# A change to a kernel

A Trainium2 kernel in raw Bass. Each change is traced through the code before it is run; then its result is given, and at the end why.

## The inputs

From the reference program:

~~~python
D_MODEL = 1024
BATCH = 1
SEQ = 256
DEPTH = 2
DEC_BATCH = 8
DEC_SEQ = 1
PAST_LEN = 1024
PAGE_SIZE = 128
N_A_LAYERS = DEPTH // 2
N_B_LAYERS = DEPTH - N_A_LAYERS
CHUNK = 128
D_A = D_MODEL
A_GROUPS = 8
A_GROUP_DIM = D_A // A_GROUPS
N_HEADS = 8
HEAD_DIM = D_MODEL // (2 * N_HEADS)
V_DIM = 2 * HEAD_DIM
ROT_DIM = HEAD_DIM // 4
ROPE_THETA = 500000.0
Q_BLOCK = 128
N_EXPERTS = 16
N_EXPERT_GROUPS = 4
EXPERTS_PER_GROUP = N_EXPERTS // N_EXPERT_GROUPS
TOP_K = 2
D_EXPERT = 512
DEEPNORM_ALPHA = (2 * DEPTH) ** 0.25
DEEPNORM_BETA = (8 * DEPTH) ** -0.25
LN_EPS = 1e-5
kernel_name = 'yoco_gmlp_diffattn_moe_step'
~~~

The reference program's inputs, by name, type and shape:

~~~text
x_prompt: float32 [1, 256, 1024]
x_sample: float32 [8, 1, 1024]
cache_k: float32 [80, 128, 8, 2, 64]
cache_v: float32 [80, 128, 8, 128]
page_table: int32 [8, 8]
c_prompt: float32 [1, 1024]
c_sample: float32 [8, 1024]
ada_w: float32 [2, 1024, 6144]
ada_b: float32 [2, 6144]
ln_g: float32 [2, 2, 1024]
ln_b: float32 [2, 2, 1024]
a_w_in: float32 [1, 1024, 2048]
a_ln_g: float32 [1, 1024]
a_ln_b: float32 [1, 1024]
a_w_s: float32 [1, 8, 128, 128]
a_b_s: float32 [1, 8, 128]
a_w_out: float32 [1, 1024, 1024]
kv_w_k: float32 [1024, 1024]
kv_w_v: float32 [1024, 1024]
b_w_q: float32 [1, 1024, 1024]
b_lam_q1: float32 [1, 64]
b_lam_k1: float32 [1, 64]
b_lam_q2: float32 [1, 64]
b_lam_k2: float32 [1, 64]
b_subln_g: float32 [1, 128]
b_w_o: float32 [1, 1024, 1024]
router_w: float32 [1024, 16]
router_bias: float32 [16]
moe_w_gate: float32 [2, 16, 1024, 512]
moe_w_up: float32 [2, 16, 1024, 512]
moe_w_down: float32 [2, 16, 512, 1024]
~~~

## The kernel

This version passes the check below. Parts that the changes do not touch are left out, as marked.

~~~python
import math
from contextlib import ExitStack, contextmanager
import numpy as np
import concourse.bass as bass
from concourse import mybir
F32 = mybir.dt.float32
I32 = mybir.dt.int32
ALU = mybir.AluOpType
ACT = mybir.ActivationFunctionType
AX = mybir.AxisListType
P = 128
D = 1024
C = D // P
TP = 256
NB = 8
T = TP + NB
DEPTH = 2
NE = 16
EG = 4
FE = 512
FB = FE // P
H = 8
HD = 64
# ... lines 24 to 27 left out
ROT = HD // 4
ALPHA = (2 * DEPTH) ** 0.25
EPS = 1e-5
LAM_INIT = 0.8 - 0.6 * math.exp(-0.3 * 1)
NEG = -1e30
# ... lines 33 to 41 stand in the diff
    k[:, K_ID:K_ID + P] = np.eye(P)
    half = ROT // 2
    for c in range(2):
        for i in range(half):
            a, b = c * HD + i, c * HD + half + i
# ... lines 47 to 64 stand in the diff
        self.sem, self.n, self.turn = sem, 0, None
    def add(self, k=1):
        self.n += k
        return self.value()
    def value(self, back=0):
        v = self.n - back
        return v if self.turn is None else self.turn + v
@contextmanager
def turns(eng, count, per):
    before = {t: t.n for t in per}
# ... lines 75 to 80 left out
        t.turn = None
        t.n = before[t] + k * count
def build(nc, a, o):
    with ExitStack() as ctx:
        def sb(name, shape, dt=F32):
            return ctx.enter_context(nc.sbuf_tensor(name, shape, dt))
        def sem(name):
            return ctx.enter_context(nc.semaphore(name))
        wring = sb("wring", [P, SLOTS, TILE])
        kst = sb("kst", [P, K_N])
# ... lines 91 to 99 stand in the diff
        wsT = sb("wsT", [P, 8, P])
        bsb = sb("bsb", [P, 8, P])
        ws00 = sb("ws00", [P, 8])
        rw = sb("rw", [P, C, NE])
# ... lines 104 to 112 stand in the diff
        lgT = sb("lgT", [NE, T])
        lg = sb("lg", [P, 3, NE])
        score = sb("score", [P, 3, NE])
        sel = sb("sel", [P, 3, NE])
        top = [sb(f"top{i}", [P, 3, NE]) for i in range(2)]
# ... lines 118 to 133 stand in the diff
        mrow = mrows[0:NR, :].rearrange("p (b n) -> p b n", b=2)
        psc = mrows[:, :].rearrange("p (j c s) -> p j c s", j=2, c=2)
# ... lines 136 to 139 left out
        smx = lamx[:, 2:4, :].rearrange("p a d -> p (a d)")
        wnew = lamx[:, 2, :].rearrange("p (b h) -> p b h", b=NB)
# ... lines 142 to 149 stand in the diff
        sS, sE = tokB[:, 0, :], tokB[:, 1, :]
        ksm = ws[:, :, :].rearrange("p g n -> p (g n)")
        osb = bsb[:, :, :].rearrange("p g n -> p (g n)")
        qtok = wsT[:, :, :].rearrange("p g n -> p (g n)")
        pj = [ctx.enter_context(nc.psum_tensor(f"pj{i}", [P, 512], F32)) for i in range(NBANK)]
        tb = [ctx.enter_context(nc.psum_tensor(f"tb{i}", [P, 512], F32)) for i in range(2)]
        st = [ctx.enter_context(nc.psum_tensor(f"st{i}", [P, T], F32)) for i in range(2)]
# ... lines 157 to 159 left out
        stored = {n: sem(f"{n}_stored") for n in ("cv", "kp", "ks", "vp", "vs", "yp", "ys")}
        pool_own = sem("pool_own")
        ws_masked = sem("ws_masked")
        c_silu = sem("c_silu")
        pj_done, pj_evac = sem("pj_done"), sem("pj_evac")
        tb_done, tb_evac = sem("tb_done"), sem("tb_evac")
        st_done = sem("st_done")
        dve_own = sem("dve_own")
        op_ready = sem("op_ready")
        act_in = sem("act_in")
# ... lines 170 to 176 stand in the diff
        @block.tensor
        def _(pe):
            g, b, sd = Tally(pj_done), Tally(tb_done), Tally(st_done)
            op, an, sqn = Tally(op_ready), Tally(a_ready), Tally(sq_ready)
            loads = [0] * SLOTS
            banks = [0]
            def loaded(s, k=1, turn=0):
                loads[s] += 16 * k
                pe.wait_ge(slot_in[s], turn + loads[s])
            def operand():
                pe.wait_ge(op_ready, op.add())
            def squares():
                pe.wait_ge(sq_ready, sqn.add())
            def group(rows, n, pairs):
# ... lines 191 to 199 left out
            def small(parts):
                if b.n >= 2:
                    pe.wait_ge(tb_evac, b.value(1))
                bank = tb[b.n % 2]
                for (rows, c0, n), fn in parts:
                    m = fn(bank[0:rows, c0:c0 + n])
                m.then_inc(tb_done, 1)
                b.add()
            def emptied():
                pe.wait_ge(tb_evac, b.value())
            def tr(src, rows=P):
                return lambda dst: pe.transpose(dst, src, ident[0:rows, 0:rows])
            def mm(lhsT, rhs, start=True, stop=True):
                return lambda dst: pe.matmul(dst, lhsT, rhs, start=start, stop=stop)
            def project(s, src, turn=0):
                loaded(s, turn=turn)
                w = wring[:, s, :].rearrange("p (k n) -> p k n", n=512)
                for f in range(4):
# ... lines 218 to 224 stand in the diff
            def norm(src):
                stat(src, 0)
                squares()
                stat(sqT, 1)
            def to_tokens(src):
                for q in range(2):
                    small([((NB, c * P, P), tr(src[:, 4 * q + c, TP:T])) for c in range(4)])
                for j in range(2):
                    for q in range(2):
                        small([((P, c * P, P), tr(src[:, 4 * q + c, j * P:(j + 1) * P])) for c in range(4)])
# ... lines 235 to 281 left out
            def moe(l):
                operand()
# ... lines 284 to 316 stand in the diff
            operand()
            for s in (0, 1, 3, 4):
# ... lines 319 to 407 left out
        def _(sp):
# ... lines 409 to 412 left out
            def load(s, src, groups, n=512):
                if free[s]:
                    sp.wait_ge(*free[s])
                sp.dma_start(slot(s, n), src).then_inc(slot_in[s], 16)
                done[0] += groups
                free[s] = (pj_done, done[0])
# ... lines 419 to 428 left out
            sp.dma_start(vrow[V_SUB:V_SUB + 1, :], a["b_subln_g"]).then_inc(rows_in, 16)
            sp.dma_start(arow, a["ada_b"].rearrange("l (c p) -> (l c) p", p=P)).then_inc(rows_in, 16)
            sp.dma_start(tokB[:], a["x_prompt"][0].rearrange("(j p) d -> p j d", p=P)).then_inc(x_in, 16)
            sp.dma_start(tokA[0:NB, 2, :], a["x_sample"].rearrange("b t d -> (b t) d")).then_inc(x_in, 16)
            for n in range(12):
                load(n % SLOTS, columns("ada_w", n, 0), 1)
            for n in range(4):
# ... lines 436 to 471 stand in the diff
            for s, n in ((3, 0), (4, 1)):
                load(s, columns("kv_w_v", n), 4)
# ... lines 474 to 503 left out
            for n in range(2):
                sp.wait_ge(pj_done, spread + 3 * (7 + n))
                sp.dma_start(slot(4 + n), columns("b_w_o", n, 0)).then_inc(slot_in[4 + n], 16)
            values = at["values"]
# ... lines 508 to 510 left out
                        pages(vals, t * 2 + (2 + seq), k, 2 * seq + k, pj_done, t * 4 + (values + 2 * (seq + 1)))
            free[0] = free[1] = (pj_done, values + 14)
# ... lines 513 to 519 stand in the diff
            sp.dma_start(o["y_sample"].rearrange("b t d -> (b t) d"), tokA[0:NB, 2, :]).then_inc(stored["ys"], 16)
            for n in stored:
                sp.wait_ge(stored[n], 16)
        @block.gpsimd
        def _(pool):
            pool.dma_start(ptab[:], a["page_table"].rearrange("(o b) n -> o (b n)", o=1)).then_inc(table_in, 16)
            pool.dma_start(ws[:], a["a_w_s"][0].rearrange("g i j -> i g j")).then_inc(small_in, 16)
            pool.dma_start(bsb[:], a["a_b_s"].to_broadcast([P, 8, P])).then_inc(small_in, 16)
# ... lines 528 to 530 left out
            pool.dma_start(rbias[:], a["router_bias"].rearrange("(o e) -> o e", o=1).to_broadcast([P, NE])).then_inc(small_in, 16)
# ... lines 532 to 560 stand in the diff
            sd = Tally(st_done)
            def square(src):
                act.wait_ge(act_in, inp.add())
                act.activation(sqT[:], src, ACT.Square).then_inc(sq_ready, 1)
# ... lines 565 to 571 stand in the diff
                evac(mrow[:, n % 2, :], rows=NR, n=512)
            act.wait_ge(rows_in, 16 * 8)
            act.activation(crow, crow, ACT.Silu).then_inc(c_silu, 1)
# ... lines 575 to 578 left out
            act.wait_ge(pool_own, 1)
            norm(zT)
            for f in range(C):
                evac(yT[:, f, :])
# ... lines 583 to 615 stand in the diff
                evac(abT[:, f, :])
# ... lines 617 to 621 left out
            for s in range(NB):
# ... lines 623 to 632 stand in the diff
                    act.wait_ge(act_in, inp.add())
                    act.activation(pex[:, j, 0, 0:n], psc[:, j, 0, 0:n], ACT.Exp, bias=pst[:, j, 0:1],
                                   accum_out=pst[:, j, 2:3]).then_inc(act_out, 1)
                    act.activation(pex[:, j, 1, 0:n], psc[:, j, 1, 0:n], ACT.Exp, bias=pst[:, j, 1:2],
                                   accum_out=pst[:, j, 3:4]).then_inc(act_out, 1)
                if h:
                    act.wait_ge(tb_done, at[f"rows{h - 1}"])
# ... lines 640 to 643 left out
            act.activation(yT[:], yT[:], ACT.Sqrt).then_inc(act_out, 1)
# ... lines 645 to 649 left out
            assert g.n == at["end"]
# ... lines 651 to 657 stand in the diff
                dve.wait_ge(dve_own, own.add())
            def last_empty():
                dve.wait_ge(tb_evac, tbe.value())
            def batch():
                dve.wait_ge(tb_done, tbe.value() + 1)
                return tb[tbe.n % 2]
            def empty(ins):
                ins.then_inc(tb_evac, 1)
                tbe.add()
            def ready(ins):
                ins.then_inc(op_ready, 1)
                dve.wait_ge(op_ready, op.add())
            def ask(ins):
                ins.then_inc(act_in, 1)
                inp.add()
            def answered(n=1):
                dve.wait_ge(act_out, out.add(n))
            def mod_rows(l, n):
                bank = batch()[:, 0:64].rearrange("p (c r) -> p c r", r=16)[:, :, 0:NR]
                plus = 1.0 if (n // 2) % 3 else 0.0
                bias = adabT[:, 48 * l + 4 * n:48 * l + 4 * n + 4].unsqueeze(2).to_broadcast([P, 4, NR])
# ... lines 679 to 685 left out
            def residual(gate, groups):
                link(dve.tensor_scalar(xT[:], xT[:], ALPHA, None, ALU.mult))
                if groups:
                    dve.wait_ge(pj_evac, groups)
                for c in range(C):
                    dve.scalar_tensor_tensor(yT[:, c, 0:TP], yT[:, c, 0:TP], mT[:, gate + c, 0:1], xT[:, c, 0:TP],
                                             ALU.mult, ALU.add)
                link(dve.tensor_tensor(yT[:, :, TP:T], yT[:, :, TP:T], mT[:, gate:gate + C, 1:NR], ALU.mult))
                ready(dve.tensor_tensor(yT[:, :, TP:T], yT[:, :, TP:T], xT[:, :, TP:T], ALU.add))
            def across(x):
# ... lines 696 to 702 stand in the diff
                link(dve.tensor_tensor(src, src, across(rs[:]), ALU.mult))
# ... lines 704 to 707 left out
            def tokens(sample, prompt):
                for q in range(2):
                    empty(dve.tensor_copy(sample[0:NB, q * 512:(q + 1) * 512], batch()[0:NB, :]))
# ... lines 711 to 716 stand in the diff
            empty(dve.tensor_copy(adabT[:], bank[:, P:P + 96]))
# ... lines 718 to 744 left out
            def reduce(dst, src, op):
                link(dve.tensor_reduce(dst, src, AX.X, op))
            def first_max(dst, src, keys, shape):
                reduce(one[:], src, ALU.max)
                link(dve.tensor_tensor(dst, src, one[:].to_broadcast(shape), ALU.is_equal))
                link(dve.tensor_tensor(dst, dst, keys, ALU.mult))
# ... lines 751 to 756 stand in the diff
                bank = batch()[:, 0:3 * NE].rearrange("p (j e) -> p j e", e=NE)
# ... lines 758 to 760 left out
                full = [P, 3, NE]
# ... lines 762 to 781 left out
                keys = kidx[:].unsqueeze(1).to_broadcast(full)
# ... lines 783 to 832 stand in the diff
                last_empty()
# ... lines 834 to 838 left out
            for q in range(2):
# ... lines 840 to 846 stand in the diff
            ask(dve.tensor_reduce(lams[0:1, 0:2].unsqueeze(2), lv[:, :, 0, :], AX.X, ALU.add))
# ... lines 848 to 875 left out
            m3 = smx.rearrange("p (b x) -> p b x", b=NB)
# ... lines 877 to 903 stand in the diff
                    bank = batch()
# ... lines 905 to 945 left out
def kernel(**inputs):
    import concourse.bacc as bacc
    from concourse.bass_utils import run_bass_kernel_spmd
# ... lines 949 to 954 stand in the diff
    build(nc, ins, outs)
    r = run_bass_kernel_spmd(nc, [arrays], core_ids=[0])
    return tuple(r.results[0][f"out_{n}"] for n, _ in _OUTS)
~~~

## The check

Each version is built for the chip and then run in the instruction-level simulator with its race detector on. The run must end, and the outputs must be finite and agree with the reference within bounds. A version can fail by a data race, a semaphore race, a deadlock, NaN or inf, wrong values, a read of memory that it has not written, or a refusal by the build. The simulator fills memory that was never written with NaN and refuses most reads of bytes that still belong to an earlier tile.

## Change 1, to the kernel above

~~~diff
--- before.py
+++ after.py
@@ -33,9 +33,15 @@
 SLOTS = 6
 TILE = 4096
 NBANK = 4
+TOP = 2
+SLOT_N = TOP * T
+SPAN = P
+PACK = SLOT_N + SPAN
+NK = -(-SLOT_N // P)
+LAST = SLOT_N - (NK - 1) * P
 NR = 1 + NB
-K_ID, K_ROT, K_ONE, K_MEAN, K_MASK, K_COS, K_SIN = 0, 128, 256, 384, 512, 768, 768 + T
-K_N = 768 + 2 * T
+K_ID, K_ROT, K_ONE, K_TRI, K_MASK, K_IOTA, K_PART = 0, 128, 256, 384, 512, 768, 768 + T
+K_N = 768 + T + 5
 V_LNG, V_LNB, V_AG, V_AB, V_SUB, V_N = 0, 32, 64, 72, 80, 81
 def constants():
     k = np.zeros((P, K_N), np.float32)
@@ -47,18 +53,24 @@
             k[b, K_ROT + a] = -1.0
             k[a, K_ROT + b] = 1.0
     k[:, K_ONE:K_ONE + P] = 1.0
-    k[:, K_MEAN:K_MEAN + P] = 1.0 / D
+    k[:, K_TRI:K_TRI + P] = np.arange(P)[:, None] < np.arange(P)[None, :]
+    k[:, K_IOTA:K_IOTA + T] = np.arange(T)
     k[:, K_MASK + P:K_MASK + 2 * P] = np.where(
         np.arange(P)[:, None] >= np.arange(P)[None, :], 0.0, NEG)
+    k[:, K_PART:K_PART + 5] = np.arange(P)[:, None] + P * np.arange(5)[None, :]
+    return k
+def rotary():
+    k = np.zeros((P, 2, T), np.float32)
+    half = ROT // 2
     inv = 1.0 / (np.float32(500000.0) ** (np.arange(0, ROT, 2, dtype=np.float32) / ROT))
     pos = np.concatenate([np.arange(TP), np.full(NB, PAST)]).astype(np.float32)
     ang = (pos[None, :] * inv.astype(np.float32)[:, None]).astype(np.float32)
-    k[:, K_COS:K_COS + T] = 1.0
+    k[:, 0] = 1.0
     for c in range(2):
         for r in range(2):
             a = c * HD + r * half
-            k[a:a + half, K_COS:K_COS + T] = np.cos(ang)
-            k[a:a + half, K_SIN:K_SIN + T] = np.sin(ang)
+            k[a:a + half, 0] = np.cos(ang)
+            k[a:a + half, 1] = np.sin(ang)
     return k
 class Tally:
     def __init__(self, sem):
@@ -91,9 +103,8 @@
         xT = sb("xT", [P, C, T])
         hT = sb("hT", [P, C, T])
         yT = sb("yT", [P, C, T])
-        sqT = sb("sqT", [P, C, T])
-        abT = sb("abT", [P, 2 * C, T])
-        cqT = sb("cqT", [P, C, T])
+        reg1 = sb("reg1", [P, C * PACK])
+        reg2 = sb("reg2", [P, C * PACK])
         tokA = sb("tokA", [P, 3, D])
         tokB = sb("tokB", [P, 2, D])
         ws = sb("ws", [P, 8, P])
@@ -104,9 +115,7 @@
         rbias = sb("rbias", [P, NE])
         vT = sb("vecT", [P, V_N])
         adabT = sb("adabT", [P, 96])
-        crows = sb("crows", [P, D])
         cT = sb("cT", [P, C, NR])
-        mrows = sb("mrows", [P, D])
         mT = sb("mT", [P, 48, NR])
         rs = sb("rs", [P, T])
         epsc = sb("epsc", [P, 1])
@@ -118,16 +127,40 @@
         key = sb("key", [P, 3, NE])
         pair = [sb(f"pair{i}", [P, 3, EG]) for i in range(4)]
         one = sb("one", [P, 3, 1])
+        stack = sb("stack", [P, 3, 4, NE])
+        sg = sb("sg", [P, 3, 6])
+        ncol = sb("ncol", [NE, 1])
+        pos = sb("pos", [P, 3, NE])
+        nrow = sb("nrow", [P, 2 * NE])
+        lim = sb("lim", [P, 2, NE])
+        starts = sb("starts", [1, 3 * NE + 1], I32)
+        startf = sb("startf", [1, 3 * NE + 1])
         kidx = sb("kidx", [P, NE])
-        kint = sb("kint", [P, NE], I32)
         ptab = sb("ptab", [1, NB * NPG], I32)
         lamx = sb("lamx", [P, 4, HD])
         lams = sb("lams", [1, 5])
         nlam = sb("nlam", [P, 1])
         subg = sb("subg", [P, 1])
         pst = sb("pst", [P, 2, 6])
-        snew = sb("snew", [P, NB, 16])
         scol = sb("scol", [P, 1])
+        abT = reg1[:, 0:2 * C * T].rearrange("p (c t) -> p c t", t=T)
+        crows = reg1[:, 2 * C * T:C * PACK]
+        cqT = reg2[:, 0:C * T].rearrange("p (c t) -> p c t", t=T)
+        sqT = reg2[:, C * T:2 * C * T].rearrange("p (c t) -> p c t", t=T)
+        mrows = reg2[:, 2 * C * T:C * PACK]
+        xg = reg1[:, :].rearrange("p (c n) -> p c n", n=PACK)
+        yg = reg2[:, :].rearrange("p (c n) -> p c n", n=PACK)
+        yr = reg1[:, 0:NK * D].rearrange("p (k n) -> p k n", n=D)
+        pick = yT[:, :, :].rearrange("p c t -> p (c t)")[:, 0:3 * SLOT_N].rearrange("p (j n) -> p j n", n=SLOT_N)
+        put = hT[:, :, :].rearrange("p c t -> p (c t)")[:, 0:NK * T].rearrange("p (k t) -> p k t", t=T)
+        piece = hT[:, :, :].rearrange("p c t -> p (c t)")[:, 0:2048].rearrange("p (b k n) -> p b k n", b=2, n=P)
+        flatB = tokB[:, :, :].rearrange("p b n -> p (b n)")
+        aT = flatB[:, 0:1024].rearrange("p (b f n) -> p b f n", b=2, n=P)
+        upT = flatB[:, 1024:1536].rearrange("p (f n) -> p f n", n=P)
+        sgB = flatB[:, 0:4 * T].rearrange("p (i t) -> p i t", t=T)
+        xe = tokA[:, 0:2, :].rearrange("p b (c n) -> p b c n", n=P)
+        cos, sin = flatB[:, 0:T], flatB[:, T:2 * T]
+        snew = stack[:, :, :, :].rearrange("p j i e -> p (j i) e")[:, 0:NB, :]
         vrow = tokA[0:V_N, 0, 0:P]
         arow = tokA[0:96, 0, P:2 * P]
         crow = crows[0:NR, :]
@@ -142,8 +175,6 @@
         srow = lamv[0:1, 0:2, :].rearrange("o a d -> o (a d)")
         uT = abT[:, 0:C, :]
         zT = abT[:, C:2 * C, :]
-        aT = cqT[:, :, :].rearrange("p (b f) t -> p b f t", b=2)
-        upT = tokB[:, :, :].rearrange("p b n -> p (b n)")[:, 0:FB * T].rearrange("p (f t) -> p f t", f=FB)
         ident = kst[:, K_ID:K_ID + P]
         qbc = yT[:, :, :].rearrange("p c t -> p (c t)")[:, 0:2 * D].rearrange("p (b n) -> p b n", b=2)
         prod = sqT[:, :, :].rearrange("p c t -> p (c t)")[:, 0:2 * D]
@@ -170,7 +201,11 @@
         act_out = sem("act_out")
         sq_ready = sem("sq_ready")
         a_ready = sem("a_ready")
-        acc_done = sem("acc_done")
+        xe_ready = sem("xe_ready")
+        yg_clear = sem("yg_clear")
+        rotary_in = sem("rotary_in")
+        routed = sem("routed")
+        more = [{n: sem(f"more{l}_{n}") for n in ("x", "piece", "done", "silu", "evac", "mask")} for l in range(DEPTH)]
         keys_used = sem("keys_used")
         at = {}
         block = ctx.enter_context(nc.Block())
@@ -218,7 +253,7 @@
                     group(P, T, [(w[:, k, f * P:(f + 1) * P], src[:, k, :]) for k in range(C)])
             def stat(src, which):
                 for k in range(C):
-                    m = pe.matmul(st[which][:, :], kst[:, K_MEAN:K_MEAN + P], src[:, k, :],
+                    m = pe.matmul(st[which][:, :], kst[:, K_ONE:K_ONE + P], src[:, k, :],
                                   start=(k == 0), stop=(k == C - 1))
                 m.then_inc(st_done, 1)
                 sd.add()
@@ -284,33 +319,105 @@
                 small([((NE, 0, T), mm(rw[:, k, :], hT[:, k, :], k == 0, k == C - 1)) for k in range(C)])
                 emptied()
                 small([((n, NE * j, NE), tr(lgT[:, j * P:j * P + n], NE)) for j, n in enumerate((P, P, NB))])
+                at[f"router{l}"] = b.n
+                to_tokens(hT)
                 operand()
-                small([((NE, P * j, n), tr(lg[0:n, j, :], n)) for j, n in enumerate((P, P, NB))])
+                tiles = (P, P, NB)
+                small([((NE, 0, 1), mm(key[0:n, j, :], kst[0:n, K_ONE:K_ONE + 1], j == 0, j == 2))
+                       for j, n in enumerate(tiles)])
                 emptied()
-                for e in range(NE):
-                    small([((P, 0, T), mm(ident[0:NE, e:e + 1].to_broadcast([NE, P]), lgT[:]))])
+                count = ncol[:, 0:1].to_broadcast([NE, P])
+                below = kst[0:NE, K_TRI:K_TRI + NE]
+                parts = []
+                for j, n in enumerate(tiles):
+                    at_j = (n, NE * j, NE)
+                    parts.append((at_j, mm(ncol[:, 0:1].to_broadcast([NE, n]), below, True, False)))
+                    for i in range(j):
+                        parts.append((at_j, mm(kst[:, K_ONE:K_ONE + n], key[:, i, :], False, False)))
+                    parts.append((at_j, mm(kst[0:n, K_TRI:K_TRI + n], key[0:n, j, :], False, True)))
+                parts.append(((P, 3 * NE, NE), mm(count, ident[0:NE, 0:NE])))
+                parts.append(((P, 4 * NE, NE), mm(count, below)))
+                small(parts)
+                operand()
+                for c in range(C):
+                    for half in range(2):
+                        group(P, T, [(tokA[0:n, j, c * P:(c + 1) * P], pick[0:n, j, half * T:(half + 1) * T])
+                                     for j, n in enumerate(tiles)])
                 at[f"moe{l}"] = g.n
+                xn = Tally(xe_ready)
+                xn.n = NE * l
+                def block4(s, n, blocks, src):
+                    w = wring[:, s, :].rearrange("p (k n) -> p k n", n=n)
+                    bank = pj[banks[0] % NBANK]
+                    banks[0] += 1
+                    pe.wait_ge(pj_evac, g.value(NBANK - 1))
+                    for i, f in enumerate(blocks):
+                        for k in range(4096 // n):
+                            m = pe.matmul(bank[:, i * P:(i + 1) * P], w[:, k, f * P:(f + 1) * P], src[:, k, :],
+                                          start=(k == 0), stop=(k == 4096 // n - 1))
+                    m.then_inc(pj_done, 1)
+                    g.add()
                 def step(s3, up, par, turn=0):
                     if up:
-                        project(s3, hT, turn)
-                        project(s3 + 1, hT, turn)
+                        pe.wait_ge(xe_ready, xn.add())
+                        for s in (s3, s3 + 1):
+                            loaded(s, turn=turn)
+                            block4(s, 512, range(FB), xe[:, int(s3 > 0), :, :])
                     if par is not None:
                         loaded(s3 + 2, turn=turn)
                         pe.wait_ge(a_ready, an.add())
-                        w = wring[:, s3 + 2, :].rearrange("p (k n) -> p k n", n=D)
-                        for d in range(C):
-                            group(P, T, [(w[:, k, d * P:(d + 1) * P], aT[:, par, k, :]) for k in range(FB)])
+                        for d in range(2):
+                            block4(s3 + 2, D, range(4 * d, 4 * d + 4), aT[:, par, :, :])
                 step(0, True, None)
                 step(3, True, 0)
                 step(0, True, 1)
-                with turns(pe, 6, {g: 32, an: 2}) as i:
+                with turns(pe, 6, {g: 8, an: 2, xn: 2}) as i:
                     step(3, True, 0, i * 16)
                     step(0, True, 1, i * 16)
                 for s in range(SLOTS):
                     loads[s] += 16 * 5
                 step(3, True, 0)
                 step(0, False, 1)
+                pe.wait_ge(pj_evac, g.n)
+                at[f"moe{l}_main"] = g.n
+                more_pe(l)
+                small([((6, P * j, n), tr(sg[0:n, j, :], n)) for j, n in enumerate(tiles)])
+                emptied()
+                for i in range(4):
+                    small([((P, 0, T), mm(ident[0:4, i:i + 1].to_broadcast([4, P]), lgT[0:4, :]))])
+                for k in range(NK):
+                    n = P if k < NK - 1 else LAST
+                    for q in range(2):
+                        small([((n, c * P, P), tr(yg[:, 4 * q + c, k * P:k * P + n])) for c in range(4)])
+                operand()
+                for c in range(C):
+                    group(P, T, [(yr[0:(P if k < NK - 1 else LAST), k, c * P:(c + 1) * P], put[0:(P if k < NK - 1 else LAST), k, :])
+                                 for k in range(NK)])
                 at[f"moe{l}_end"] = g.n
+            def more_pe(l):
+                m = more[l]
+                pe.wait_ge(routed, l + 1)
+                many = pe.value_load(starts[0:1, 3 * NE:3 * NE + 1], min_val=0, max_val=1)
+                with pe.If(many):
+                    x, p_, ev = Tally(m["x"]), Tally(m["piece"]), Tally(m["evac"])
+                    with turns(pe, NE, {x: 2, p_: 32 * 24, ev: 24}):
+                        for half in range(2):
+                            pe.wait_ge(m["x"], x.add())
+                            for rnd in range(12):
+                                pe.wait_ge(m["piece"], p_.add(32))
+                                if rnd < 4:
+                                    for b_ in range(2):
+                                        for k in range(C):
+                                            i = pe.matmul(pj[b_][:, 0:P], piece[:, b_, k, :], xe[:, 0, k, :],
+                                                          start=(k == 0), stop=(k == C - 1))
+                                else:
+                                    for k in range(FB):
+                                        i = pe.matmul(pj[0][:, 0:P], piece[:, k // 2, k % 2, :], aT[:, 0, k, :],
+                                                      start=(k == 0), stop=(k == FB - 1))
+                                i.then_inc(m["done"], 1)
+                                pe.wait_ge(m["evac"], ev.add())
+                with pe.Else():
+                    pe.nop()
             moe(0)
             operand()
             norm(yT)
@@ -436,36 +543,61 @@
                 load(n, columns("a_w_in", n, 0), 4)
             for n in range(2):
                 load(4 + n, columns("a_w_out", n, 0), 4)
+            def more_sp(l):
+                m = more[l]
+                sp.wait_ge(routed, l + 1)
+                many = sp.value_load(starts[0:1, 3 * NE:3 * NE + 1], min_val=0, max_val=1)
+                with sp.If(many):
+                    sp.wait_ge(pj_evac, at[f"moe{l}_main"])
+                    done = Tally(m["evac"])
+                    w = [a[n][l].rearrange("e (k p) n -> e p k n", p=P) for n in ("moe_w_gate", "moe_w_up", "moe_w_down")]
+                    with turns(sp, NE, {done: 24}) as e:
+                        for half in range(2):
+                            for rnd in range(12):
+                                for b_ in range(2):
+                                    if rnd < 4:
+                                        src = w[b_][bass.ds(e, 1), :, :, rnd * P:(rnd + 1) * P]
+                                        dst = piece[:, b_, :, :]
+                                    else:
+                                        src = w[2][bass.ds(e, 1), :, 2 * b_:2 * b_ + 2, (rnd - 4) * P:(rnd - 3) * P]
+                                        dst = piece[:, b_, 0:2, :]
+                                    sp.dma_start(dst, src.rearrange("a p k n -> p (a k) n")).then_inc(m["piece"], 16)
+                                sp.wait_ge(m["evac"], done.add())
+                with sp.Else():
+                    sp.nop()
             def moe_loads(l):
                 gate = a["moe_w_gate"][l].rearrange("e (k p) n -> e p k n", p=P)
                 up = a["moe_w_up"][l].rearrange("e (k p) n -> e p k n", p=P)
                 down = a["moe_w_down"][l].rearrange("e (k p) n -> e p k n", p=P)
                 def step(s, e):
                     if e < NE:
-                        load(s, gate[e], 4)
-                        load(s + 1, up[e], 4)
+                        load(s, gate[e], 1)
+                        load(s + 1, up[e], 1)
                     if e > 0:
-                        load(s + 2, down[e - 1], 8, D)
+                        load(s + 2, down[e - 1], 2, D)
+                done[0] = at[f"moe{l}"]
                 step(0, 0)
                 step(3, 1)
                 step(0, 2)
-                first = at[f"moe{l}"] + 8
+                first = at[f"moe{l}"] + 2
                 with sp.Fori(0, 6) as i:
                     for k in range(2):
                         s = 3 - 3 * k
                         e = i * 2 + (3 + k)
-                        for slot_, src, n, used in ((s, gate[bass.ds(e, 1)], 512, 4), (s + 1, up[bass.ds(e, 1)], 512, 8),
-                                                    (s + 2, down[bass.ds(e - 1, 1)], D, 16)):
-                            sp.wait_ge(pj_done, i * 32 + (first + 16 * k + used))
+                        for slot_, src, n, used in ((s, gate[bass.ds(e, 1)], 512, 1), (s + 1, up[bass.ds(e, 1)], 512, 2),
+                                                    (s + 2, down[bass.ds(e - 1, 1)], D, 4)):
+                            sp.wait_ge(pj_done, i * 8 + (first + 4 * k + used))
                             sp.dma_start(slot(slot_, n), src.rearrange("a p k n -> p (a k) n")).then_inc(slot_in[slot_], 16)
-                last = first + 16 * 13
-                done[0] = last + 16
+                last = first + 4 * 13
+                done[0] = last + 4
                 for k, s in ((-1, 3), (0, 0)):
-                    for j, used in enumerate((4, 8, 16)):
-                        free[s + j] = (pj_done, last + 16 * k + used)
+                    for j, used in enumerate((1, 2, 4)):
+                        free[s + j] = (pj_done, last + 4 * k + used)
                 step(3, 15)
                 step(0, 16)
-                assert done[0] == at[f"moe{l}_end"]
+                assert done[0] == at[f"moe{l}_main"]
+                more_sp(l)
+                done[0] = at[f"moe{l}_end"]
             moe_loads(0)
             for s, n in ((0, 0), (1, 1)):
                 load(s, columns("kv_w_k", n), 4)
@@ -513,7 +645,6 @@
             free[2] = free[3] = (pj_done, values + 16)
             free[4] = (pj_done, values + 20)
             free[5] = (pj_done, values + 24)
-            done[0] = values + 24
             moe_loads(1)
             sp.wait_ge(tb_evac, at["y_tok"])
             sp.dma_start(o["y_prompt"][0].rearrange("(j p) d -> p j d", p=P), tokA[:, 0:2, :]).then_inc(stored["yp"], 16)
@@ -532,29 +663,37 @@
             for n, name in enumerate(("b_lam_q1", "b_lam_k1", "b_lam_q2", "b_lam_k2")):
                 pool.dma_start(lamv[:, n, :], a[name]).then_inc(small_in, 16)
             pool.memset(epsc[:], EPS).then_inc(pool_own, 1)
-            pool.iota(kint[:], pattern=[[-1, NE]], base=NE, channel_multiplier=0).then_inc(pool_own, 1)
+            kint = stack[:, 0, 0, :].bitcast(I32)
+            pool.iota(kint, pattern=[[-1, NE]], base=NE, channel_multiplier=0).then_inc(pool_own, 1)
             pool.wait_ge(pool_own, 2)
-            pool.tensor_copy(kidx[:], kint[:]).then_inc(pool_own, 1)
+            pool.tensor_copy(kidx[:], kint).then_inc(pool_own, 1)
             pool.wait_ge(small_in, 16 * 9)
             pool.affine_select(out=ws[:], in_=ws[:], compare_op=ALU.is_ge, fill=0.0, base=0,
                                pattern=[[0, 8], [-1, P]], channel_multiplier=1).then_inc(ws_masked, 1)
             pool.wait_ge(tb_evac, at["v_tok"])
             pool.dma_start(o["chunk_v_sample"].rearrange("l b t d -> (l b t) d"), tokA[0:NB, 2, :]).then_inc(stored["cv"], 16)
+            def clear(l):
+                pool.wait_ge(tb_evac, at[f"router{l}"])
+                pool.memset(reg2[:], 0.0).then_inc(yg_clear, 1)
+            clear(0)
+            pool.wait_ge(tb_evac, at["turn1_0"])
+            pool.dma_start(flatB[:, 0:2 * T], a["rotary"].rearrange("p a t -> p (a t)")).then_inc(rotary_in, 16)
             pool.wait_ge(tb_evac, at["k_tok"])
             pool.dma_start(o["k_prompt"][0].rearrange("(j p) h c d -> p j (h c d)", p=P), tokB[:]).then_inc(stored["kp"], 16)
             pool.dma_start(o["k_sample"].rearrange("b t h c d -> (b t) (h c d)"), ksm[0:NB, :]).then_inc(stored["ks"], 16)
             pool.wait_ge(tb_evac, at["v2_tok"])
             pool.dma_start(o["v_prompt"][0].rearrange("(j p) h e -> p j (h e)", p=P), tokA[:, 0:2, :]).then_inc(stored["vp"], 16)
             pool.dma_start(o["v_sample"].rearrange("b t h e -> (b t) (h e)"), tokA[0:NB, 2, :]).then_inc(stored["vs"], 16)
+            clear(1)
         @block.scalar
         def _(act):
-            g, inp, an, acc = Tally(pj_evac), Tally(act_in), Tally(a_ready), Tally(acc_done)
+            g, inp, an = Tally(pj_evac), Tally(act_in), Tally(a_ready)
             banks = [0]
             def evac(dst, func=ACT.Copy, rows=P, n=T):
                 bank = pj[banks[0] % NBANK]
                 banks[0] += 1
                 act.wait_ge(pj_done, g.add())
-                act.activation(dst, bank[0:rows, 0:n], func).then_inc(pj_evac, 1)
+                act.activation(dst, bank[0:rows, 0:n] if n < 512 or rows < P else bank[:, :].rearrange("p (f n) -> p f n", n=P), func).then_inc(pj_evac, 1)
             def answer(dst, src, func, **kw):
                 act.wait_ge(act_in, inp.add())
                 act.activation(dst, src, func, **kw).then_inc(act_out, 1)
@@ -565,7 +704,7 @@
             def norm(src):
                 square(src)
                 act.wait_ge(st_done, sd.add(2))
-                act.activation(rs[:], st[1][:, :], ACT.Sqrt, bias=epsc[:, 0:1]).then_inc(act_out, 1)
+                act.activation(rs[:], st[1][:, :], ACT.Sqrt, bias=epsc[:, 0:1], scale=1.0 / D).then_inc(act_out, 1)
             def rows(l, n):
                 if n >= 2:
                     act.wait_ge(tb_done, at[f"turn{l}_{n - 2}"])
@@ -583,33 +722,49 @@
             norm(yT[:])
             def moe(l):
                 answer(score[:], lg[:], ACT.Exp)
+                for c in range(C):
+                    for half in range(2):
+                        evac(xg[:, c, half * T:(half + 1) * T])
+                act.wait_ge(routed, l + 1)
+                act.wait_ge(yg_clear, l + 1)
                 def up(par, wait):
-                    for f in range(FB):
-                        evac(aT[:, par, f, :], ACT.Silu)
+                    evac(aT[:, par, :, :], ACT.Silu, n=512)
                     if wait:
                         act.wait_ge(a_ready, an.add())
-                    for f in range(FB):
-                        evac(upT[:, f, :])
-                def down(wait):
-                    if wait:
-                        act.wait_ge(acc_done, acc.add())
-                    for d in range(C):
-                        evac(sqT[:, d, :])
+                    evac(upT, n=512)
+                def down(e):
+                    first = act.value_load(starts[0:1, bass.ds(e, 1)], min_val=0, max_val=SLOT_N)
+                    for d in range(2):
+                        evac(yg[:, 4 * d:4 * d + 4, bass.ds(first, P)], n=512)
                 up(0, False)
                 up(1, True)
-                down(False)
+                down(0)
                 up(0, True)
-                down(True)
-                with turns(act, 6, {g: 32, an: 2, acc: 2}):
+                down(1)
+                with turns(act, 6, {g: 8, an: 2}) as i:
                     up(1, True)
-                    down(True)
+                    down(i * 2 + 2)
                     up(0, True)
-                    down(True)
+                    down(i * 2 + 3)
                 up(1, True)
-                down(True)
-                down(True)
+                down(14)
+                act.wait_ge(pj_evac, g.value())
+                down(15)
                 an.add()
-                acc.add()
+                m = more[l]
+                many = act.value_load(starts[0:1, 3 * NE:3 * NE + 1], min_val=0, max_val=1)
+                with act.If(many):
+                    done = Tally(m["done"])
+                    with turns(act, NE, {done: 24}):
+                        for half in range(2):
+                            for rnd in range(4):
+                                act.wait_ge(m["done"], done.add())
+                                act.activation(aT[:, 0, rnd, :], pj[0][:, 0:P], ACT.Silu).then_inc(m["silu"], 1)
+                            done.add(8)
+                with act.Else():
+                    act.nop()
+                for c in range(C):
+                    evac(yT[:, c, :])
             moe(0)
             norm(yT[:])
             for f in range(2 * C):
@@ -623,10 +778,10 @@
                 if s >= 2:
                     act.wait_ge(keys_used, 2 * (s - 1))
                 for n in range(2):
-                    evac(qbc[:, s % 2, n * 512:(n + 1) * 512], n=512)
+                    evac(qbc[:, s % 2, n * 512:(n + 1) * 512].rearrange("p (f n) -> p f n", n=P), n=512)
                 rows(1, 4 + s)
             answer(sE, sE, ACT.Exp)
-            answer(snew[:], snew[:], ACT.Exp)
+            answer(snew, snew, ACT.Exp)
             for h in range(H):
                 for j in range(2):
                     n = (j + 1) * P
@@ -651,7 +806,7 @@
         @block.vector
         def _(dve):
             own, tbe, op, inp, out = Tally(dve_own), Tally(tb_evac), Tally(op_ready), Tally(act_in), Tally(act_out)
-            an, acc, gp = Tally(a_ready), Tally(acc_done), Tally(pj_evac)
+            an, gp = Tally(a_ready), Tally(pj_evac)
             sd = Tally(st_done)
             def link(ins):
                 ins.then_inc(dve_own, 1)
@@ -696,7 +851,7 @@
                 return x.unsqueeze(1).to_broadcast([P, C, T])
             def norm(src, dst, g0, b0):
                 dve.wait_ge(st_done, sd.add())
-                ask(dve.tensor_tensor(src, src, across(st[0][:, :]), ALU.subtract))
+                ask(dve.scalar_tensor_tensor(src, across(st[0][:, :]), -1.0 / D, src, ALU.mult, ALU.add))
                 sd.add()
                 answered()
                 link(dve.reciprocal(rs[:], rs[:]))
@@ -711,6 +866,7 @@
                 for j in range(2):
                     for q in range(2):
                         empty(dve.tensor_copy(prompt[:, j, q * 512:(q + 1) * 512], batch()[:, :]))
+            dve.memset(pos[:], 0.0)
             link(dve.memset(lg[:], 0.0))
             bank = batch()
             link(dve.tensor_copy(vT[:], bank[:, 0:V_N]))
@@ -751,6 +907,33 @@
                 reduce(one[:], dst, ALU.max)
                 link(dve.tensor_tensor(dst, dst, one[:].to_broadcast(shape), ALU.is_equal))
             dve.wait_ge(pool_own, 3)
+            def more_dve(l):
+                m = more[l]
+                many = dve.value_load(starts[0:1, 3 * NE:3 * NE + 1], min_val=0, max_val=1)
+                with dve.If(many):
+                    done, silu, ev, x, ms = (Tally(m[n]) for n in ("done", "silu", "evac", "x", "mask"))
+                    with turns(dve, NE, {done: 24, silu: 8, ev: 24, x: 2, ms: 18}) as e:
+                        for half in range(2):
+                            first = dve.value_load(starts[0:1, bass.ds(e + NE * (half + 1), 1)], min_val=0, max_val=SLOT_N)
+                            dve.tensor_scalar(upT[:, 0, :], kst[:, K_IOTA:K_IOTA + P], lim[:, half, bass.ds(e, 1)], None,
+                                              ALU.is_lt).then_inc(m["mask"], 1)
+                            dve.wait_ge(m["mask"], ms.add())
+                            dve.tensor_copy(xe[:, 0, :, :], xg[:, :, bass.ds(first, P)]).then_inc(m["x"], 1)
+                            x.add()
+                            for rnd in range(12):
+                                dve.wait_ge(m["done"], done.add())
+                                if rnd < 4:
+                                    dve.wait_ge(m["silu"], silu.add())
+                                    i = dve.tensor_tensor(aT[:, 0, rnd, :], aT[:, 0, rnd, :], pj[1][:, 0:P], ALU.mult)
+                                else:
+                                    dve.tensor_tensor(upT[:, 1, :], pj[0][:, 0:P], upT[:, 0, :], ALU.mult).then_inc(m["mask"], 1)
+                                    dve.wait_ge(m["mask"], ms.add())
+                                    row = yg[:, rnd - 4:rnd - 3, bass.ds(first, P)]
+                                    i = dve.tensor_tensor(row, row, upT[:, 1:2, :], ALU.add)
+                                i.then_inc(m["evac"], 1)
+                                dve.wait_ge(m["evac"], ev.add())
+                with dve.Else():
+                    dve.nop()
             def moe(l):
                 modulate(24, 32)
                 empty(dve.tensor_copy(lgT[:], batch()[0:NE, 0:T]))
@@ -783,50 +966,96 @@
                 first_max(top[0][:], sel[:], keys, full)
                 link(dve.scalar_tensor_tensor(sel[:], top[0][:], 2 * NEG, sel[:], ALU.mult, ALU.add))
                 first_max(top[1][:], sel[:], keys, full)
-                link(dve.tensor_tensor(top[0][:], top[0][:], top[1][:], ALU.add))
-                link(dve.tensor_tensor(score[:], score[:], top[0][:], ALU.mult))
+                ready(dve.tensor_tensor(key[:], top[0][:], top[1][:], ALU.add))
+                for n in (("cv",), ("vp", "vs"))[l]:
+                    dve.wait_ge(stored[n], 16)
+                tokens(tokA[:, 2, :], tokA)
+                empty(dve.tensor_copy(ncol[:], batch()[0:NE, 0:1]))
+                link(dve.tensor_tensor(score[:], score[:], key[:], ALU.mult))
                 reduce(one[:], score[:], ALU.add)
                 link(dve.reciprocal(one[:], one[:]))
-                ready(dve.tensor_tensor(lg[:], score[:], one[:].to_broadcast(full), ALU.mult))
-                empty(dve.tensor_copy(lgT[:], batch()[0:NE, 0:T]))
-                for e in range(NE):
-                    empty(dve.tensor_copy(abT[:, e, :], batch()[:, 0:T]))
+                link(dve.tensor_tensor(score[:], score[:], one[:].to_broadcast(full), ALU.mult))
+                bank = batch()
+                dve.tensor_copy(pos[:, 0:2, :], bank[:, 0:2 * NE].rearrange("p (j e) -> p j e", e=NE))
+                dve.tensor_copy(pos[0:NB, 2, :], bank[0:NB, 2 * NE:3 * NE])
+                empty(dve.tensor_copy(nrow[:], bank[:, 3 * NE:5 * NE]))
                 last_empty()
-                link(dve.memset(yT[:], 0.0))
+                for i in range(2):
+                    dve.tensor_tensor(stack[:, :, i, :], top[i][:], pos[:], ALU.mult)
+                    link(dve.tensor_tensor(stack[:, :, 2 + i, :], top[i][:], score[:], ALU.mult))
+                reduce(sg[:, :, 0:4].unsqueeze(3), stack[:], ALU.add)
+                link(dve.tensor_scalar(sg[:, :, 4:6], sg[:, :, 0:2], -float(T), None, ALU.add))
+                for j in range(3):
+                    for half in range(2):
+                        at_h = pick[:, j, half * T:(half + 1) * T]
+                        s0 = 4 * half
+                        iota = kst[:, K_IOTA:K_IOTA + T]
+                        link(dve.tensor_scalar(at_h, iota, sg[:, j, s0:s0 + 1], None, ALU.is_equal))
+                        i = dve.scalar_tensor_tensor(at_h, iota, sg[:, j, s0 + 1:s0 + 2], at_h, ALU.is_equal, ALU.add)
+                ready(i)
+                dve.tensor_copy(startf[:, 0:NE], nrow[0:1, NE:2 * NE])
+                for k in range(2):
+                    dve.tensor_scalar(startf[:, NE * (k + 1):NE * (k + 2)], nrow[0:1, NE:2 * NE], float(SPAN * (k + 1)),
+                                      float(SLOT_N), ALU.add, ALU.min)
+                    dve.tensor_scalar(lim[:, k, :], nrow[:, 0:NE], -float(SPAN * (k + 1)), None, ALU.add)
+                reduce(startf[:, 3 * NE:3 * NE + 1], nrow[0:1, 0:NE], ALU.max)
+                link(dve.tensor_scalar(startf[:, 3 * NE:3 * NE + 1], startf[:, 3 * NE:3 * NE + 1], float(SPAN), None, ALU.is_gt))
+                dve.tensor_copy(starts[:], startf[:]).then_inc(routed, 1)
+                dve.wait_ge(routed, l + 1)
+                link(dve.memset(xg[:, :, SLOT_N:PACK], 0.0))
+                dve.wait_ge(pj_evac, at[f"moe{l}"])
                 gp.n = at[f"moe{l}"]
-                def gated(par, e):
-                    dve.wait_ge(pj_evac, gp.add(8))
-                    link(dve.tensor_tensor(aT[:, par, :, :], aT[:, par, :, :], upT, ALU.mult))
-                    dve.tensor_tensor(aT[:, par, :, :], aT[:, par, :, :], abT[:, bass.ds(e, 1), :].to_broadcast([P, FB, T]),
-                                      ALU.mult).then_inc(a_ready, 1)
+                xn = Tally(xe_ready)
+                xn.n = NE * l
+                def gather(par, e):
+                    first = dve.value_load(starts[0:1, bass.ds(e, 1)], min_val=0, max_val=SLOT_N)
+                    dve.tensor_copy(xe[:, par, :, :], xg[:, :, bass.ds(first, P)]).then_inc(xe_ready, 1)
+                    xn.add()
+                def gated(par, groups):
+                    dve.wait_ge(pj_evac, gp.add(groups))
+                    dve.tensor_tensor(aT[:, par, :, :], aT[:, par, :, :], upT, ALU.mult).then_inc(a_ready, 1)
                     an.add()
-                def added():
-                    dve.wait_ge(pj_evac, gp.add(8))
-                    dve.tensor_tensor(yT[:], yT[:], sqT[:], ALU.add).then_inc(acc_done, 1)
-                    dve.wait_ge(acc_done, acc.add())
-                gated(0, 0)
-                gated(1, 1)
-                added()
+                gather(0, 0)
+                gather(1, 1)
                 gated(0, 2)
-                added()
-                with turns(dve, 6, {gp: 32, own: 2, an: 2, acc: 2}) as i:
-                    gated(1, i * 2 + 3)
-                    added()
-                    gated(0, i * 2 + 4)
-                    added()
-                gated(1, 15)
-                added()
-                added()
-                residual(40, None)
+                gather(0, 2)
+                gated(1, 2)
+                with turns(dve, 6, {gp: 8, an: 2, xn: 2}) as i:
+                    gather(1, i * 2 + 3)
+                    gated(0, 4)
+                    gather(0, i * 2 + 4)
+                    gated(1, 4)
+                gather(1, 15)
+                gated(0, 4)
+                gated(1, 4)
+                dve.wait_ge(pj_evac, gp.add(4))
+                assert gp.n == at[f"moe{l}_main"]
+                more_dve(l)
+                empty(dve.tensor_copy(lgT[0:6, :], batch()[0:6, 0:T]))
+                for i in range(4):
+                    empty(dve.tensor_copy(sgB[:, i, :], batch()[:, 0:T]))
+                for k in range(NK):
+                    n = P if k < NK - 1 else LAST
+                    for q in range(2):
+                        empty(dve.tensor_copy(yr[0:n, k, q * 512:(q + 1) * 512], batch()[0:n, :]))
+                last_empty()
+                for k in range(NK):
+                    mine = kst[:, K_PART + k:K_PART + k + 1]
+                    dve.scalar_tensor_tensor(put[:, k, :], sgB[:, 0, :], mine, sgB[:, 2, :], ALU.is_equal, ALU.mult)
+                    link(dve.scalar_tensor_tensor(rs[:], sgB[:, 1, :], mine, sgB[:, 3, :], ALU.is_equal, ALU.mult))
+                    i = dve.tensor_tensor(put[:, k, :], put[:, k, :], rs[:], ALU.add)
+                    if k < NK - 1:
+                        link(i)
+                ready(i)
+                residual(40, at[f"moe{l}_end"])
             moe(0)
             ready(norm(yT[:], xT, V_LNG + 8, V_LNB + 8))
             for n in range(4):
                 mod_rows(1, n)
             last_empty()
             modulate(0, 8)
-            cos = kst[:, K_COS:K_COS + T]
-            sin = kst[:, K_SIN:K_SIN + T]
-            for x in (uT, cqT[:]):
+            dve.wait_ge(rotary_in, 16)
+            for x in (uT, cqT):
                 for h in range(H):
                     turned = sqT[:, h, :]
                     empty(dve.tensor_tensor(turned, batch()[:, 0:T], sin, ALU.mult))
@@ -840,7 +1069,7 @@
                 empty(dve.tensor_scalar(qtok[0:NB, q * 512:(q + 1) * 512], batch()[0:NB, :], HD ** -0.5, None, ALU.mult))
             ready(dve.tensor_tensor(rs[:, 0:64].rearrange("p (h b) -> p h b", b=NB), cqT[:, :, TP:T], uT[:, :, TP:T], ALU.mult))
             for c in range(2):
-                empty(dve.tensor_scalar(snew[:].rearrange("p b (h c) -> p c h b", c=2)[:, c],
+                empty(dve.tensor_scalar(snew.rearrange("p b (h c) -> p c h b", c=2)[:, c],
                                         batch()[:, 0:64].rearrange("p (h b) -> p h b", b=NB), HD ** -0.5, None, ALU.mult))
             lv = lamv.rearrange("o (a b) d -> o a b d", b=2)
             link(dve.tensor_tensor(lv[:, :, 0, :], lv[:, :, 0, :], lv[:, :, 1, :], ALU.mult))
@@ -877,27 +1106,27 @@
             ready(dve.tensor_reduce(m3, by_page, AX.X, ALU.max))
             empty(dve.tensor_reduce(scol[:], batch()[:, 0:P], AX.X, ALU.max))
             empty(dve.tensor_copy(srow, batch()[0:1, 0:P]))
-            empty(dve.tensor_tensor(m3, batch()[:, 0:P].rearrange("p (b x) -> p b x", b=NB), snew[:], ALU.max))
+            empty(dve.tensor_tensor(m3, batch()[:, 0:P].rearrange("p (b x) -> p b x", b=NB), snew, ALU.max))
             last_empty()
             e4 = sE.rearrange("p (b g x) -> p b g x", b=NB, g=NPG)
             wide = [P, NB, NPG, 16]
             ask(dve.tensor_tensor(e4, sS.rearrange("p (b g x) -> p b g x", b=NB, g=NPG),
                                   m3.unsqueeze(2).to_broadcast(wide), ALU.subtract))
-            ask(dve.tensor_tensor(snew[:], snew[:], m3, ALU.subtract))
+            ask(dve.tensor_tensor(snew, snew, m3, ALU.subtract))
             dve.wait_ge(act_in, inp.value())
             answered()
             ready(dve.tensor_reduce(m3, sE.rearrange("p (b g x) -> p b x g", b=NB, g=NPG), AX.X, ALU.add))
             answered()
-            empty(dve.tensor_tensor(m3, batch()[:, 0:P].rearrange("p (b x) -> p b x", b=NB), snew[:], ALU.add))
+            empty(dve.tensor_tensor(m3, batch()[:, 0:P].rearrange("p (b x) -> p b x", b=NB), snew, ALU.add))
             last_empty()
             link(dve.reciprocal(smx, smx))
             odd = smx.rearrange("p (x c) -> p x c", c=2)[:, :, 1:2]
             link(dve.tensor_scalar(odd, odd, nlam[:, 0:1], None, ALU.mult))
             dve.tensor_tensor(e4, e4, m3.unsqueeze(2).to_broadcast(wide), ALU.mult)
-            link(dve.tensor_tensor(snew[:], snew[:], m3, ALU.mult))
+            link(dve.tensor_tensor(snew, snew, m3, ALU.mult))
             e5 = sE.rearrange("p (b x c) -> p b x c", b=NB, c=2)
             dve.tensor_tensor(sW.rearrange("p b g h -> p b (g h)"), e5[:, :, :, 0], e5[:, :, :, 1], ALU.add)
-            n4 = snew[:].rearrange("p b (h c) -> p b h c", c=2)
+            n4 = snew.rearrange("p b (h c) -> p b h c", c=2)
             ready(dve.tensor_tensor(wnew, n4[:, :, :, 0], n4[:, :, :, 1], ALU.add))
             for h in range(H):
                 for c in range(2):
@@ -949,6 +1178,7 @@
     nc = bacc.Bacc("TRN2", target_bir_lowering=False, num_devices=1)
     arrays = {f"in_{n}": np.ascontiguousarray(v) for n, v in inputs.items()}
     arrays["in_consts"] = constants()
+    arrays["in_rotary"] = rotary()
     ins = {n[3:]: nc.dram_tensor(n, v.shape, mybir.dt.from_np(v.dtype), kind="ExternalInput").ap()
            for n, v in arrays.items()}
     outs = {n: nc.dram_tensor(f"out_{n}", s, F32, kind="ExternalOutput").ap() for n, s in _OUTS}
~~~

### Trace

1. Hunks in order.
- Constants: `K_MEAN`, `K_COS`, `K_SIN` leave; `K_TRI`, `K_IOTA`, `K_PART` enter; TOP*T = 528 slots, PACK 656, NK 5, LAST 16.
- Buffers: `sqT`, `abT`, `cqT`, `crows`, `mrows` become views of `reg1` and `reg2`; `kint` and `snew` of `stack`; `pick`, `put`, `piece`, `xe`, `aT`, `upT`, `sgB`, `cos`, `sin` are views too.
- Semaphores: `acc_done` leaves; `xe_ready`, `yg_clear`, `rotary_in`, `routed` and twelve `more` enter.
- PE: `stat` uses ones; `moe` routes, gathers 16 groups, runs experts on 128 columns, overflow, combine.
- SP: `more_sp`, smaller group counts. Pool: `clear`, rotary load. ACT: 512-wide evacuations at a runtime column. DVE: positions, `gather`, `more_dve`, `put`.

2. Space is close, so it is added in bytes per partition. wring 98304, kst 4148, xT/hT/yT 25344, reg1+reg2 41984, tokA+tokB 20480, ws/wsT/bsb 12288, ws00/rw/rbias 608, vT/adabT/cT/mT 2724, rs/epsc/lgT 2116, lg/score/sel/top/key/pair/one 1356. The new group stack 768, sg 72, ncol 4, pos 192, nrow 128, lim 128, starts and startf 392 is 1684. kidx, ptab, lamx, lams, nlam, subg, pst, scol add 1424. The sum is 212460. The Trainium skill's SBUF page leaves 224 − 16, about 208 KiB. Rounding each tensor to 32 bytes adds 372: 212832, which barely fits. A coarser rounding of 64 would not fit, so this is a real but small risk.

3. View bounds. `yr` is 5120 of 5248; `pick` 1584 of 2112; `put` 1320; `piece` 2048 of 2112; `aT`+`upT` 1536 of 2048. All are inside.

4. Norm. Ones give a sum; `-1.0 / D` with mult and add gives src − mean, and `scale=1.0 / D` restores the variance before `epsc`. Same value as before, and only one PSUM tensor input.

5. Routing values. `K_TRI` is p < column, so `count` times `below` gives each expert's start, and the tile terms give the rank within it. The groups share a bank, but each runs start to stop before the next, so the clearing described in the PSUM page costs nothing. DVE reads only written parts: `bank[0:NB, 2 * NE:3 * NE]` for the third tile, with `pos` memset first. `sg` columns 0, 1 are positions, 2, 3 gates, 4, 5 positions − 264; `s0 = 4 * half` picks the right pair.

6. Does the order of `ready` and `operand` match? PE: hT, `key`, `pick`, `put`. DVE: modulate, `ready(key)`, `ready(i)` after pick, `ready(i)` after put, then residual's own. PE issues six `to_tokens` batches before `operand()` for key; DVE signals key without waiting for them and then empties them. No cycle.

7. Expert groups after `at["moe"]`: e0 up 1, 2; e1 up 3, 4; e0 down 5, 6; e2 up 7, 8; e1 down 9, 10. Each loop trip is 8, ending at 58; e15 up 59, 60; e14 down 61, 62; e15 down 63, 64. DVE waits 2, 4, then 8 and 12 per trip up to 52, then 56, 60, 64; those are exactly the up groups of e0 to e15. SP: `first = moe + 2`, slot 3 waits 3, slot 4 waits 4, slot 5 waits 6; then 7, 8, 10. After the loop `done[0]` is 58 and reaches 64, so its assert holds. `xe_ready` is 3 + 12 + 1 = 16 and `a_ready` 16 on each side.

8. Can `gather` overwrite `xe` while PE reads it? `gather(0, 2)` follows a wait for group 2, after e0's up; in trip i, `gather(1, ...)` follows the wait that covers the previous odd expert's up. The first gather overwrites tokens in tokA after `dve.wait_ge(pj_evac, at[f"moe{l}"])`, when all 16 pick groups are finished. Closed.

9. `down` writes 128 columns, overlapping the next expert's start. Is ACT's WAW ordered? Group 9 on PE waits `pj_evac` for 5, and group 10 for 6; e1's ACT writes wait for `pj_done` 9 and 10, hence after e0's writes to the same chunks. The same distance holds in the loop. e14 to e15 is only two groups apart, where that fails; the explicit `act.wait_ge(pj_evac, g.value())` covers it. Columns reach at most 528 + 128 = 656.

10. Are read-before-write bytes present? `xg` columns 0 to 527 come from evacuations and 528 to 655 from memset. An oversized expert leaves yg columns past 128 zero because `pool.memset(reg2[:], 0.0)` precedes ACT's `yg_clear` wait; no earlier expert reaches beyond the current start + 128.

11. Does `clear` wipe live bytes? It waits for the evacuated router batches. By then PE's stat reads of `sqT` are earlier in its in-order stream, and attention's users of `cqT` and `mrows` precede moe(1). The layer 0 modulation rows sit in partly omitted lines; the visible 12 loads precede a_w_in. clear(1) follows the v2_tok wait without conflict.

12. Overflow branch. SP fills `piece` (hT) after `pj_evac` main; PE waits 32 per round, both DMAs' full counts, and the next DMA waits `evac`. Per expert: evac 24, piece 768, silu 8, mask 9 × 2 = 18, done 4 + 8 twice = 24; all match `turns`. PE overwrites pj[0] and pj[1] only after `evac`, which follows `silu`. Two halves cover ranks 128 to 383, enough for 264. All four engines test the same `starts` cell after `routed`; DVE waits for it too.

13. Combine. PE waits for all main evacuations before transposing yg, and overflow additions are covered by `ev`. `put` compares `sgB` with partition + 128k and uses `rs` with links between passes. The last `yr` tile uses 16 rows on both operands. `residual(40, at[f"moe{l}_end"])` waits for yT. ACT's rewriting of yT follows PE's reading of `pick`.

14. Shared tokB and stack. Rotary loads after `turn1_0`, which DVE evacuates after its `sgB` reads and the residual; DVE waits `rotary_in` before cos and sin. Later k tokens overwrite tokB on DVE in order. tokA's reuse waits for `cv`, then `vp` and `vs`. `kint` is finished at `pool_own` 3; `snew` lives only between the two moe calls.

15. Operands: the 512-wide evacuations all use [P, 4, 128] on both sides in printed calls, rows=NR staying two-dimensional. Any call in omitted lines is unseen.

16. No printed line yields a fault. The riskiest access is ACT's runtime-column overlap in `down`, closed by bank distance and the extra wait before `down(15)`. The remaining doubt is the very small space margin. The forecast is a pass.

Verdict before the run: it passes the check (chance of passing: 74 in 100).

### Result

The version passed the check.

## Why change 1 passed

A near version failed with a data race:

~~~text
RaceCondition: Single-core race (core 0)
WRITE(tokA) without proper synchronization with prior op READ(tokA) which is PE instruction #3083, but this WRITE is only synchronized with PE instructions through #3074.
Prior Instruction I-3127 :  PE Matmult out=[dt.float32@pj0_set+128:[[512, 128], [1, 128]]] in=[dt.float32@tokA_set:[[3072, 128], [1, 128]], dt.float32@wring_set+128:[[24576, 128], [1, 128]]] start_tensor_calc=True stop_tensor_calc=False tile_size=(128, 128) tile_position=(0, 0) 
Current Instruction I-8387 : DVE TensorCopy out=[dt.float32@tokA_set:[[3072, 128], [1, 1024]]] in=[dt.float32@reg1_set:R[DVE_tmp_8390][[5248, 128], [656, 8], [1, 128]]]  update:S[xe_ready]++1
~~~

From that version to this one:

~~~diff
--- before.py
+++ after.py
@@ -1021,12 +1021,11 @@
                 gather(0, 2)
                 gated(1, 2)
-                gather(1, 3)
+                with turns(dve, 6, {gp: 8, an: 2, xn: 2}) as i:
+                    gather(1, i * 2 + 3)
+                    gated(0, 4)
+                    gather(0, i * 2 + 4)
+                    gated(1, 4)
+                gather(1, 15)
                 gated(0, 4)
-                gather(0, 4)
-                with turns(dve, 6, {gp: 8, an: 2, xn: 2}) as i:
-                    gated(1, 4)
-                    gather(1, i * 2 + 5)
-                    gated(0, 4)
-                    gather(0, i * 2 + 6)
                 gated(1, 4)
                 dve.wait_ge(pj_evac, gp.add(4))
~~~

The most breakable place is the `xe_ready` count. PE starts layer `l` at `xn.n = NE * l` and waits once per expert, so DVE must raise it exactly 16 times per layer. The passing order does: gathers 0, 1, 2, twelve in `with turns(dve, 6, {gp: 8, an: 2, xn: 2}) as i:`, then `gather(1, 15)`.

The near version gathers 0 to 4 before the loop and `i * 2 + 5`, `i * 2 + 6` inside it. That is 5 + 12 = 17, the last being `gather(0, 16)`, an expert that does not exist. In layer 1 PE's first wait is for 17, already met by the surplus increment, so PE may read `xe` before `gather(0, 0)` writes it.

The message fits. The write is a `TensorCopy` into `tokA` with `update:S[xe_ready]++1`. It is ordered only through PE #3074, while #3083 reads `tokA` against the weights at `wring_set+128`. Nine instructions on is the second block's first matmul of a gate group in slot 0, and #3074 is likely the last gather matmul, which `dve.wait_ge(pj_evac, at[f"moe{l}"])` covers. That this is layer 1's first gather is likely; the message does not name the layer. The rule is the code's own count.

On a chip. No chip run of this version is shown, and a pass in the simulator leaves that open.

The trace in hindsight. Step 7 decided it: "3 + 12 + 1 = 16" is the balance the near version loses at 17. Step 8 closes the reuse of `xe` within a layer, and the pass settles both for the simulator.

False, step 7: the waits up to 64 are "exactly the up groups of e0 to e15". They are 17 values; e15's up ends at 60, and 64 is the end of e15's down, taken by the bare `gp.add(4)`.

Step 2's sum recounts to 212460 and 212832. Its 32-byte rounding is a guess, and the pass settles that the space sufficed. Steps 11 and 14 lean on left-out lines for the modulation rows and `turn1_0`.

To carry over. When a producer's loop is reordered around a count that the consumer resets per layer, as with `xn.n = NE * l`, count the increments per layer, prologue and tail included. One surplus meets the next layer's first wait before its data is written.
